# A change to a kernel

A Trainium2 kernel in raw Bass. Each change is traced through the code before it is run; then its result is given, and at the end why.

## The inputs

From the reference program:

~~~python
D_MODEL = 1024
BATCH = 1
SEQ = 256
DEPTH = 1
A_HEADS = 8
A_HEAD_DIM = 64
A_WIDTH = A_HEADS * A_HEAD_DIM
MOBA_BLOCK = 256
MOBA_TOPK = 3
MOBA_Q_CHUNK = 32
B_HEADS = 8
B_NOPE = 64
B_ROPE = 32
B_V = 64
B_WIDTH = B_HEADS * B_V
Q_LORA = 256
KV_LORA = 128
MLA_Q_BLOCK = 128
PEER_HEADS = 8
PEER_NKEYS = 128
PEER_EXPERTS = PEER_NKEYS * PEER_NKEYS
PEER_HALF = 128
PEER_QDIM = 2 * PEER_HALF
PEER_TOPK = 16
PEER_TOKEN_CHUNK = 128
ROPE_THETA = 10000.0
RMS_EPS = 1e-6
IN_WIDTHS = (A_WIDTH, A_WIDTH, A_WIDTH, Q_LORA, KV_LORA, B_ROPE, D_MODEL, D_MODEL)
IN_TOTAL = 3 * A_WIDTH + Q_LORA + KV_LORA + B_ROPE + 2 * D_MODEL
DEPTH_2 = 2
PLE_DIM = 256
N_EVEN = (DEPTH_2 + 1) // 2
N_ODD = DEPTH_2 // 2
A_WIDTH_2 = D_MODEL // 2
A_GROUPS = 4
A_GROUP_DIM = A_WIDTH_2 // A_GROUPS
A_CHUNK = 128
B_HEADS_2 = 4
B_HEAD_DIM = (D_MODEL // 2) // B_HEADS_2
B_WIDTH_2 = B_HEADS_2 * B_HEAD_DIM
B_CONV = 4
B_CHUNK = 64
C_HEADS = 8
C_HEAD_DIM = D_MODEL // (2 * C_HEADS)
Q_BLOCK = 128
def setup_inputs(seed=0):
    out = dict(first_inputs(seed))
    for name, value in second_inputs(seed + 1).items():
        if name != "x":
            out[name + "_2"] = value
    return out
def setup_inputs(seed=0):
    import zlib
    import numpy as np
    out = dict(_drawn_inputs(seed))
    spreads = {}
    factors = {'mix_norm_g': 7.725,
     'q_norm_g': 8.0,
     'kv_norm_g': 8.0,
     'ffn_norm_g': 26.08,
     'gmlp_v_gain_2': 3.643,
     'gdn_a_log_2': 3.092,
     'attn_q_gain_2': 2.991,
     'attn_k_gain_2': 3.301,
     'diff_lambda_2': 5.582,
     'ln_ple_2': 5.002}
    for name, (base, spread) in spreads.items():
        noise = np.random.default_rng([zlib.crc32(name.encode()), seed]).standard_normal(out[name].shape)
        drawn = base * np.exp(spread * noise) if base else spread * noise
        out[name] = __import__('jax').numpy.asarray(drawn.astype(out[name].dtype))
    for name, factor in factors.items():
        out[name] = (out[name] * factor).astype(out[name].dtype)
    return out
~~~

## The kernel

This version passes the check below. Parts that the changes do not touch are left out, as marked.

~~~python
from contextlib import ExitStack
import math
import numpy as np
import concourse.bass as bass
from concourse import mybir
F32 = mybir.dt.float32
F32R = mybir.dt.float32r
BF16 = mybir.dt.bfloat16
FP16 = mybir.dt.float16
U32 = mybir.dt.uint32
I32 = mybir.dt.int32
ACT = mybir.ActivationFunctionType
ALU = mybir.AluOpType
AX_X = mybir.AxisListType.X
P = 128
# ... lines 16 to 26 left out
PE_H, NKEYS, TOPK = 8, 128, 16
# ... lines 28 to 31 left out
GATE = 2.0 ** 15
TURN = [6.28125, 0.00193500518798828125, 2 * math.pi - 6.28125 - 0.00193500518798828125]
D_FF = 4 * D
PLE = 256
LAM_INIT = 0.8 - 0.6 * math.exp(-0.3)
RING = 4
AHEAD = 3
# ... lines 39 to 62 left out
def chunk_plan():
    plan, first = [], {}
    def rows(name, src, blocks, c0, width):
        first[name] = len(plan)
        plan.extend((src, "row", k, c0, width) for k in blocks)
    def cols(name, src, blocks):
        first[name] = len(plan)
# ... lines 70 to 88 left out
    for layer in range(2):
        if layer:
# ... lines 91 to 95 left out
            first["out_o"] = len(plan)
            plan.extend(("w_out_o", "pair", b, 512 * n, D) for n, b in OUT_ORDER)
        first[f"mlp{layer}"] = len(plan)
        for f in range(D_FF // P + 1):
            if f < D_FF // P:
                plan.append((f"w_mlp1_{layer}", "col", f, 0, D))
# ... lines 102 to 105 left out
    return plan, first
PLAN, FIRST = chunk_plan()
GROUPS = ["qk", "vc", "ga", "qup", "kvup", "br_a", "br_b", "wout", "v", "zba", "uv", "out_e",
          "mlp0", "gate0", "ple0", "q1", "k1", "mlp1", "gate1", "ple1"]
U0, V0 = FIRST["u"], FIRST["v"]
HALF = NKEYS // 2
QUAD = 4
BETWEEN = 2180
# ... lines 114 to 119 stand in the diff
LOOPS.update({FIRST[f"mlp{n}"] + MLP_SKIP: MLP_ROUNDS for n in range(2)})
SOLVE = [
    ("a", "kbT", "kT", -1), ("aT", "kT", "kbT", -1),
    ("N2", "N1T", "N1", 1), ("N2T", "N1", "N1T", 1),
    ("Y+", "YT", "N2", 2), ("YT+", "N2", "YT", 2),
# ... lines 125 to 141 left out
    for name, count in signals:
# ... lines 143 to 173 left out
def program(nc, ins, out):
    ctx = ExitStack()
    with ctx:
        base = -(-nc.sbuf_base // 32) * 32
        def at(name, offset, shape, dtype=F32):
            return nc.alloc_sbuf_tensor_at(name, shape, dtype, offset=base + offset)
        sems = {}
        def sem(name):
            name = SHARED.get(name, (name, 0))[0]
            if name not in sems:
                sems[name] = ctx.enter_context(nc.semaphore(name))
            return sems[name]
        def upto(name, value):
            return value + SHARED.get(name, (name, 0))[1]
        KB = 1024
        BIG, HT, MISC = 48 * KB, 176 * KB, 192 * KB
        w_raw = at("w_raw", 0, [P, RING, 1024])
        w_hi = at("w_hi", 16 * KB, [P, RING, 1024], F32R)
        w_lo = at("w_lo", 32 * KB, [P, RING, 1024], F32R)
# ... lines 193 to 247 left out
        def big(name, kb, shape, dtype=F32):
            assert kb * KB + 4 * int(np.prod(shape[1:])) <= 128 * KB, name
            return at(name, BIG + int(kb * KB), shape, dtype)
# ... lines 251 to 275 left out
        sums = big("sums", 119.625, [P, 16, 2])
# ... lines 277 to 279 left out
        act_e = big("act_e", 0, [P, NKEYS, SEQ])
        QPT = big("QPT", 64, [P, 16, SEQ])
        KST = big("KST", 80, [P, 16, NKEYS])
        SC = big("SC", 88, [P, NT, 16, NKEYS])
# ... lines 284 to 290 left out
        tk_pf = big("tk_pf", 115, [P, 2, NT, PE_H, TOPK])
        tk_c = big("tk_c", 117, [P, 256])
        tk_sel = big("tk_sel", 118, [P, 2, NT, PE_H, TOPK])
        tk_e = big("tk_e", 96, [P, PE_H, TOPK, TOPK])
        W_hi = at("W_hi", HT, [P, 4, SEQ], F32R)
# ... lines 296 to 301 stand in the diff
        RB = big("RB", 119, [P, SEQ])
        QKVF = big("QKVF", 9, [P, 12, SEQ])
        UV = big("UV", 21, [P, NT, D])
        Z = big("Z", 29, [P, NT, 512])
        Qt = big("Qt", 33, [P, NT, G_H, P])
# ... lines 307 to 362 left out
        acc = [ctx.enter_context(nc.psum_tensor(f"acc{i}", [P, 512], F32)) for i in range(4)]
        col = [ctx.enter_context(nc.psum_tensor(f"col{i}", [P, 512], F32)) for i in range(2)]
        mb = [ctx.enter_context(nc.psum_tensor(f"mb{i}", [P, 512], F32)) for i in range(2)]
# ... lines 366 to 428 left out
        def used(eng, j, i=0):
            eng.wait_ge(sem(f"used{j % RING}"), upto(f"used{j % RING}", j // RING + i + 1))
        @block.sync
        def _(sp):
            sp.dma_start(X[:, 0, :], x_dram[:, 0, :]).then_inc(sem("x0_in"), 16)
            sp.dma_start(cols[:, :], ins["cols"]).then_inc(sem("cols_in"), 16)
            def load(j, src=None, i=0):
                s = j % RING
                use = j // RING + i
                if j >= RING:
                    sp.wait_ge(sem(f"hi{s}"), upto(f"hi{s}", use))
                    sp.wait_ge(sem(f"lo{s}"), upto(f"lo{s}", use))
                width = PLAN[j][4]
                dst = w_raw[:, s, 0:width]
                if PLAN[j][1] == "pair":
                    dst = dst.rearrange("p (k c) -> p k c", k=2)
                sp.dma_start(dst, src_of(j) if src is None else src).then_inc(sem(f"raw{s}"), 16)
            j = 0
            while j < len(PLAN):
                if j == RING:
                    sp.dma_start(pos_i[:, :], ins["positions"]).then_inc(sem("pos_in"), 16)
                    sp.dma_start(rows_f[:, :], ins["freqs"].to_broadcast([P, N_FREQ])).then_inc(
                        sem("freq_in"), 16)
                if j == FIRST["query"] + 5:
                    sp.wait_ge(sem("ev_wout"), upto("ev_wout", 4))
                    sp.dma_start(KST[:, :, :], ins["sub_keys"]).then_inc(sem("keys_in"), 16)
                if j == FIRST["query"] + 8:
                    sp.wait_ge(sem("ev_wout"), upto("ev_wout", 4))
# ... lines 457 to 476 stand in the diff
                j += 1
            for b in range(4):
                t, c = b // 2, slice((b % 2) * 512, (b % 2 + 1) * 512)
                sp.wait_ge(sem("x_ple1"), upto("x_ple1", b + 1))
                sp.dma_start(out_dram[:, t, c], X[:, t, c]).then_inc(sem("stored"), 16)
            sp.wait_ge(sem("stored"), 64)
            sp.wait_ge(sem("x_spilled"), 16)
        @block.tensor
        def _(pe):
            mm = nc.tensor.matmul
            def hi_in(j, i=0):
                pe.wait_ge(sem(f"hi{j % RING}"), upto(f"hi{j % RING}", j // RING + i + 1))
            def lo_in(j, i=0):
                pe.wait_ge(sem(f"lo{j % RING}"), upto(f"lo{j % RING}", j // RING + i + 1))
            def chunk_in(j, i=0):
                hi_in(j, i)
                lo_in(j, i)
            def row_chunk(j, i, hi, lo, first, last, freed=None, second_half=None, order=range(NT),
# ... lines 495 to 514 left out
                m.then_inc(sem(f"used{s}"), 1)
            def row_group(g, freed, hi=None, lo=None, blocks=None, norm=None, before=None,
                          stream=None, last_by_half=False, **chunk):
                j0 = FIRST[g]
                hi = hi or (lambda k: lambda t: hT_hi[:, k, t * P:(t + 1) * P])
                lo = lo or (lambda k: lambda t: hT_lo[:, k, t * P:(t + 1) * P])
                count = last_of[g] - j0 + 1
# ... lines 522 to 531 left out
            def col_chunk(j, i, bank, norm=None, hi=hT_hi, lo=hT_lo):
# ... lines 533 to 543 left out
                m.then_inc(sem(f"used{s}"), 1)
# ... lines 545 to 598 left out
            def scores(u):
# ... lines 600 to 605 left out
                mm(col[u % 2][:, P:3 * P], q[:, P:2 * P], k, start=True, stop=True).then_inc(
                    sem("scores"), 1)
            def causal_fills(u, probs, done, freed):
# ... lines 609 to 613 left out
                m.then_inc(sem(done), 1)
            def values(u, pt, v, o, done):
                mm(o(0), pt[:, 0:P], v(0), start=True, stop=True)
                mm(o(1), pt[:, P:2 * P], v(0), start=True, stop=False)
                mm(o(1), pt[:, 2 * P:3 * P], v(1), start=False, stop=True).then_inc(sem(done), 1)
# ... lines 619 to 641 left out
            def y_map(br, b, bank, done):
# ... lines 643 to 648 left out
                m.then_inc(sem(done), 1)
            def gate_b(u):
# ... lines 651 to 667 left out
                if kk:
                    m.then_inc(sem(f"used{s}"), 1)
# ... lines 670 to 727 left out
            for n in range(16):
# ... lines 729 to 737 left out
                col_chunk(FIRST["query"] + n, 0, n % 2, norm=T_QUERY if n == 0 else None,
                          hi=hq_hi, lo=hq_lo)
                if n in (5, 8, 12):
                    key_scores((5, 8, 12).index(n))
            def u_chunk(q, r):
                n = r * 4 + q
                if not (isinstance(n, int) and n < 2):
                    pe.wait_ge(sem("u_sum"), n - 1)
                slot = (U0 + q) % RING
                chunk_in(U0 + q, r)
                wh = w_hi[:, slot, :].rearrange("p (k n) -> p k n", k=KD)
                wl = w_lo[:, slot, :].rearrange("p (k n) -> p k n", k=KD)
                both = col[q % 2][:, :].rearrange("p (a s) -> p a s", a=2)
# ... lines 751 to 755 left out
                m.then_inc(sem(f"used{slot}"), 1)
            def gates(s):
                pe.wait_ge(sem("hot"), s + 1)
                if s >= 2:
                    pe.wait_ge(sem("gated"), s - 1)
                for t in range(QUAD):
                    o = mb[s % 2][:, t * P:(t + 1) * P]
# ... lines 763 to 770 stand in the diff
                    pe.wait_ge(sem("W_lo"), n + 1)
                    row_chunk(V0 + q, r, lambda t: hi[:, q, t * P:(t + 1) * P],
                              lambda t: lo[:, q, t * P:(t + 1) * P],
                              first and q == 0, last and q == 3,
                              second_half=(lambda: pe.wait_ge(sem("u_gated"), STEPS))
                              if first and q == 0 else None)
# ... lines 777 to 783 left out
            with pe.Fori(1, LOOPED // 4) as r:
# ... lines 785 to 794 left out
                u_chunk(n % 4, n // 4)
            pe.wait_ge(sem("pk_E"), upto("pk_E", 2))
            for s in range(0, STEPS, 2):
                gates(s)
                gates(s + 1)
# ... lines 800 to 808 stand in the diff
            pe.wait_ge(sem("r_diag"), 1)
            for t in range(NT):
                m = mm(mb[0][:, t * P:(t + 1) * P], ones[:, :], RD[:, t, :], start=True, stop=True)
            m.then_inc(sem("r_row"), 1)
            for n in range(12):
# ... lines 814 to 816 left out
            def token_major():
# ... lines 818 to 822 left out
                for t in range(NT):
                    mm(col[t][:, 0:G_H], masks[:, 2, :], stat[:, 16 + 4 * t:20 + 4 * t], start=True,
# ... lines 825 to 848 left out
            def uv_half(k, t):
# ... lines 850 to 853 left out
                for n, (a, b) in enumerate(splits_of(j)):
                    o, end = acc[2 * t + n][:, 0:b - a], k == KD - 1
# ... lines 856 to 860 left out
                if t:
                    m.then_inc(sem(f"used{s}"), 1)
# ... lines 863 to 883 left out
            def out_half(k, t):
# ... lines 885 to 888 left out
                for n, (a, b) in enumerate(splits_of(j)):
                    o, end = acc[2 * t + n][:, 0:b - a], k == KD - 1
# ... lines 891 to 895 left out
                if t:
                    m.then_inc(sem(f"used{s}"), 1)
# ... lines 898 to 1021 left out
            def gated_projection(layer):
# ... lines 1023 to 1029 left out
                for b in range(4):
                    t, c = b // 2, slice((b % 2) * 512, (b % 2 + 1) * 512)
                    pe.wait_ge(sem(f"ev_gate{layer}"), upto(f"ev_gate{layer}", b + 1))
                    for k in range(PLE // P):
                        s, r, end = (j0 + k) % RING, slice(t * P, (t + 1) * P), k == PLE // P - 1
# ... lines 1035 to 1169 left out
        def _(act):
            f = nc.scalar.activation
            counts = {}
            def then(ins, name):
                counts[name] = counts.get(name, 0) + 1
                ins.then_inc(sem(name), 1)
                act.wait_ge(sem(name), upto(name, counts[name]))
            def split(j, i=0):
                s = j % RING
                act.wait_ge(sem(f"raw{s}"), upto(f"raw{s}", (j // RING + 1 + i) * 16))
                if j >= RING:
                    used(act, j - RING, i)
                w = PLAN[j][4] if j < len(PLAN) else D
                f(w_hi[:, s, 0:w], w_raw[:, s, 0:w], ACT.Copy).then_inc(sem(f"hi{s}"), 1)
            done = [0]
# ... lines 1185 to 1195 left out
            def turned(turn, dst=hT_hi, behind=()):
                for k in range(KD):
                    if k % 2 == 0:
                        act.wait_ge(sem("xnT"), 4 * (turn - (turn > T_EXPERTS)) + k // 2 + 1)
                    f(dst[:, k, :], banks_of(turn)[k // 2][:, (k % 2) * SEQ:(k % 2 + 1) * SEQ],
                      ACT.Copy, scale=gain_of(turn, k)).then_inc(sem("hT_hi"), 1)
# ... lines 1202 to 1211 left out
            halves = lambda m: lambda t, n: m[:, t, n * 512:(n + 1) * 512]
            def stream_hi(name, fills=range(4)):
                for b in fills:
                    act.wait_ge(sem(name + "_T"), upto(name + "_T", b + 1))
                    f(hT_hi[:, 2 * b:2 * b + 2, :].rearrange("p k s -> p (k s)"), mb[b % 2][:, :],
                      ACT.Copy).then_inc(sem(name + "_H"), 1)
# ... lines 1218 to 1245 left out
            for b in range(4):
                act.wait_ge(sem("qa_T"), upto("qa_T", b + 1))
                f(QTA[:, 2 * b:2 * b + 2, :].rearrange("p a s -> p (a s)"), mb[b % 2][:, :],
                  ACT.Copy, scale=-A_DH ** -0.5 if b < 2 else 1.0).then_inc(sem("qa_E"), 1)
# ... lines 1250 to 1254 left out
            def copy_probs(u, dst, full, free, n, signal):
# ... lines 1256 to 1258 left out
                f(dst[:, n % 2, :], mb[n % 2][:, 0:3 * P], ACT.Copy).then_inc(sem(signal), 1)
# ... lines 1260 to 1267 left out
            for u in range(A_H + B_H):
# ... lines 1269 to 1271 left out
                f(Pr[:, u % 2, 0:P], Sm[:, u % 2, 0:P], ACT.Exp, bias=mx[:, u, 0:1], scale=-1.0,
                  accum_out=sums[:, u, 0:1]).then_inc(sem("exp0"), 1)
                f(Pr[:, u % 2, P:3 * P], Sm[:, u % 2, P:3 * P], ACT.Exp, bias=mx[:, u, 1:2],
                  scale=-1.0, accum_out=sums[:, u, 1:2]).then_inc(sem("exp"), 1)
                if u == 1:
                    for n in range(2):
# ... lines 1278 to 1280 left out
                        f(VB[:, 1, 4 * n:4 * n + 4, :], kv[:, :, B_NOPE:], ACT.Copy).then_inc(
# ... lines 1282 to 1290 left out
                if 12 <= u <= 13:
                    b = u - 12
                    act.wait_ge(sem("yA_T"), b + 1)
                    f(yA_hi[:, 2 * b:2 * b + 2, :].rearrange("p k s -> p (k s)"), mb[(u + 1) % 2][:, :],
                      ACT.Copy).then_inc(sem("yA_H"), 1)
# ... lines 1296 to 1308 left out
            def key_scores(b):
                for t in range(NT):
                    act.wait_ge(sem("scT"), 2 * b + t + 1)
                    f(SC[:, t, 4 * b:4 * b + 4, :].rearrange("p a n -> p (a n)"), mb[t][:, :],
                      ACT.Copy, scale=rstd[:, t:t + 1]).then_inc(sem("sc"), 1)
            for n in range(16):
                if n == 3:
                    for k in range(KD):
                        if k % 2 == 0:
                            act.wait_ge(sem("fullT"), k + 2)
                        f(hT_hi[:, k, :], block_of(T_EXPERTS, k), ACT.Copy).then_inc(
# ... lines 1320 to 1324 left out
                f(QPT[:, n, :], col[n % 2][:, 0:SEQ], ACT.Copy).then_inc(sem("qp"), 1)
            def u_chunk(q, r):
                split(U0 + q + AHEAD, r)
                act.wait_ge(sem("u_sum"), r * 4 + q + 1)
                f(act_e[:, r * 4 + q, :], sum_ps[q % 2], ACT.Gelu).then_inc(sem("gelu"), 1)
            def keep_gates(s):
# ... lines 1331 to 1334 left out
                f(act_e[:, known:NKEYS, tok], gate[:, known:NKEYS, :], ACT.Copy).then_inc(
                    sem("gate_kept"), 1)
            def gelu_gated(s):
                n, known = HALF + s, QUAD * (s + 1)
                act.wait_ge(sem("u_sum"), n + 1)
# ... lines 1340 to 1359 left out
            for s in range(STEPS - 1):
# ... lines 1361 to 1363 left out
                split(U0 + HALF + s + AHEAD)
            keep_gates(STEPS - 1)
            gelu_gated(STEPS - 2)
            def first_hi(q):
                f(W0_hi[:, q, :], act_e[:, q, :], ACT.Copy).then_inc(sem("W_hi"), 1)
            act.wait_ge(sem("gated"), STEPS)
            first_hi(0)
            first_hi(1)
            split(U0 + HALF + STEPS - 1 + AHEAD)
            gelu_gated(STEPS - 1)
            def gated_hi(r, q):
                c = 4 * r + q % 4 if q < 4 else 4 * (r + 1) + q % 4
                q, n = q % 4, r if q < 4 else r + 1
                if not (isinstance(c, int) and c < 4):
                    used(act, V0 + q, n - 1)
                f(W_hi[:, q, :], act_e[:, c, :], ACT.Copy).then_inc(sem("W_hi"), 1)
            def v_round(r, count=4):
                for q in range(4):
# ... lines 1382 to 1392 stand in the diff
            row_squares("ev_v", (1,))
            split_to(FIRST["zba"] + 7)
            row_squares("x_final", range(NT))
            split_to(FIRST["qkv_e"] + 1)
            act.wait_ge(sem("r12"), 1)
            for t in range(NT):
                x = f(RD[:, t, :], ident[:, :], ACT.Copy, scale=r12[:, t:t + 1])
# ... lines 1400 to 1403 left out
            for t in range(NT):
                acc_full(act, "zba", 2 * t + 1)
                f(stat[:, 8 * t:8 * t + 8], acc[2 * t + 1][:, 0:8], ACT.Copy,
                  scale=r12[:, t:t + 1]).then_inc(sem("ba"), 1)
            act.wait_ge(sem("sp"), upto("sp", 1))
# ... lines 1409 to 1421 left out
            act.wait_ge(sem("sp"), upto("sp", 2))
# ... lines 1423 to 1451 left out
            def odd_maps(ns):
                for n in ns:
                    act.wait_ge(sem("fT_T"), upto("fT_T", n + 1))
                    f(fT[:, n % 4, n // 4, :, :].rearrange("p h d -> p (h d)"), mb[1][:, :],
                      ACT.Copy).then_inc(sem("fT_A"), 1)
# ... lines 1457 to 1485 left out
            for s, (result, _, _, _) in enumerate(SOLVE):
# ... lines 1487 to 1492 left out
                for t in range(NT):
                    if result in PLAIN:
                        n = NT * s + t
                        act.wait_ge(sem("sv"), n + 1)
                        f(plain[result][:, t, :, :].rearrange("p h f -> p (h f)"),
                          solve_banks[n % 6][:, :], ACT.Copy).then_inc(sem("sv_A"), 1)
# ... lines 1499 to 1505 left out
            def delta_hi(t):
                act.wait_ge(sem("oc_T"), upto("oc_T", 3 + t))
                f(hT_hi[:, 4:8, t * P:(t + 1) * P], mb[t][:, :].rearrange("p (k s) -> p k s", k=4),
                  ACT.Copy).then_inc(sem("oc_H"), 1)
# ... lines 1510 to 1577 left out
            for b in range(4):
                act.wait_ge(sem("qm_T"), upto("qm_T", b + 1))
                f(QKT[:, 2 * b:2 * b + 2, :].rearrange("p a s -> p (a s)"), mb[b % 2][:, :],
                  ACT.Copy).then_inc(sem("qm_E"), 1)
# ... lines 1582 to 1591 left out
            def o1_hi(b, bank):
                act.wait_ge(sem("o1_T"), b + 1)
                f(hT_hi[:, 2 * b:2 * b + 2, :].rearrange("p k s -> p (k s)"), bank[:, :],
                  ACT.Copy).then_inc(sem("o1_H"), 1)
# ... lines 1596 to 1624 left out
        def _(pool):
            g = nc.gpsimd
            counts = {}
            def then(ins, name):
                counts[name] = counts.get(name, 0) + 1
                ins.then_inc(sem(name), 1)
                pool.wait_ge(sem(name), upto(name, counts[name]))
# ... lines 1632 to 1644 left out
            def rest(j, i=0):
                s = j % RING
                pool.wait_ge(sem(f"hi{s}"), upto(f"hi{s}", j // RING + 1 + i))
                if j >= RING:
                    used(pool, j - RING, i)
# ... lines 1650 to 1655 stand in the diff
                causal_mask(causal1, NEG)
                for c, base in ((0, 0), (1, P), (2, 0)):
                    g.iota(dist[:, c * P:(c + 1) * P], [[-1, P]], base=base, channel_multiplier=1,
                           allow_small_or_imprecise_dtypes=True).then_inc(sem("iota"), 1)
                then(g.memset(ones[:, :], 1.0), "ones")
# ... lines 1661 to 1674 left out
                    within(m, size)
                triangle(0, -1, -1, 1)
                triangle(1, -1, 1, -1)
                triangle(2, 0, 1, -1)
                then(g.tensor_tensor(masks[:, 4, :], masks[:, 5, :], masks[:, 3, :], ALU.subtract),
# ... lines 1680 to 1685 stand in the diff
                    sem("wst"), 1)
            then(g.memset(minus_half[:, :], -0.5), "half")
            norms = [0]
            def row_rstd():
                for t in range(NT):
                    r = slice(t, t + 1)
                    pool.wait_ge(sem("ss"), 4 * norms[0] + 2 * t + 2)
                    then(g.tensor_tensor(ms[:, r], ss[:, t, 0:1], ss[:, t, 1:2], ALU.add), "ms")
                    then(g.tensor_scalar(ms[:, r], ms[:, r], EPS, None, ALU.add), "ms")
# ... lines 1695 to 1697 left out
            def rope_cs(heads_=None):
                cs = [ang[:, :, ph, 32:48] for ph in (1, 0)]
                return cs if heads_ is None else [c.unsqueeze(2).to_broadcast([P, NT, heads_, 16])
                                                  for c in cs]
            def rotate_key():
# ... lines 1703 to 1712 left out
                g.tensor_tensor(rk[4], rk[0], rk[1], ALU.subtract).then_inc(sem("rope_k"), 1)
                g.tensor_tensor(rk[5], rk[2], rk[3], ALU.add).then_inc(sem("rope_k"), 1)
                pool.wait_ge(sem("rope_k"), 6)
                for n in range(2):
                    g.tensor_copy(KF[:, :, :, 64 + 16 * n:80 + 16 * n],
                                  rk[4 + n].unsqueeze(2).to_broadcast([P, NT, 8, 16])).then_inc(
                        sem("rope_b"), 1)
            def rotate_queries():
# ... lines 1721 to 1730 left out
                g.tensor_tensor(x1, rq[0], rq[1], ALU.subtract).then_inc(sem("rope_p"), 1)
                pool.wait_ge(sem("rope_p"), 5)
                g.tensor_tensor(x2, rq[2], rq[3], ALU.add).then_inc(sem("rope_q"), 1)
# ... lines 1734 to 1753 left out
            def delta_and_gmlp_maps():
# ... lines 1755 to 1765 left out
                for t in range(NT):
                    for m in range(M_G):
                        i = 4 * t + m
                        x = UV[:, t, 512 + m * P:512 + (m + 1) * P]
                        last = g.tensor_scalar(x, x, gsum[:, i:i + 1], gvar[:, i:i + 1], ALU.add,
# ... lines 1771 to 1781 left out
            while j < len(PLAN):
# ... lines 1783 to 1792 left out
                for layer in range(2):
                    if j == FIRST[f"gate{layer}"]:
                        row_rstd()
                        have_rstd(pool, R_MLP[layer])
                        g.tensor_tensor(rsq, rstd[:, :], rstd[:, :], ALU.mult).then_inc(
# ... lines 1798 to 1803 stand in the diff
                    with pool.Fori(0, LOOPS[j]) as i:
                        for q in range(4):
                            rest(j + q, i)
                    j += 4 * LOOPS[j]
                    continue
# ... lines 1809 to 1838 left out
        def _(dve):
            v = nc.vector
            counts = {}
            def then(ins, name="dve"):
                counts[name] = counts.get(name, 0) + 1
                ins.then_inc(sem(name), 1)
                dve.wait_ge(sem(name), upto(name, counts[name]))
# ... lines 1846 to 1857 left out
            def turned(turn, hi=hT_hi, lo=hT_lo, behind=()):
                for k in range(KD):
                    if k % 2 == 0:
                        dve.wait_ge(sem("hT_hi"), KD * turn + k + 2)
                    v.scalar_tensor_tensor(
# ... lines 1863 to 1865 left out
                        op0=ALU.mult, op1=ALU.subtract).then_inc(sem("hT"), 1)
                    if k in behind:
                        early_lo(behind.index(k))
            def stream_T(name, fills=range(4)):
                for b in fills:
                    dve.wait_ge(sem(name + "_H"), upto(name + "_H", b + 1))
                    k = slice(2 * b, 2 * b + 2)
                    v.tensor_tensor(hT_lo[:, k, :].rearrange("p k s -> p (k s)"), mb[b % 2][:, :],
                                    hT_hi[:, k, :].bitcast(F32).rearrange("p k s -> p (k s)"),
                                    ALU.subtract).then_inc(sem(name + "_E"), 1)
# ... lines 1876 to 1909 left out
            def early_lo(j):
                s, w = j % RING, PLAN[j][4]
                dve.wait_ge(sem(f"hi{s}"), upto(f"hi{s}", j // RING + 1))
                if j >= RING:
                    used(dve, j - RING)
                v.tensor_tensor(w_lo[:, s, 0:w], w_raw[:, s, 0:w], w_hi[:, s, 0:w].bitcast(F32),
                                ALU.subtract).then_inc(sem(f"lo{s}"), 1)
# ... lines 1917 to 2026 left out
            halves = [(t, n) for n in range(2) for t in range(NT)]
            gated = {}
# ... lines 2029 to 2067 left out
            for k in range(KD):
                if k % 2 == 0:
                    dve.wait_ge(sem("hT_hi"), KD * T_EXPERTS + k + 2)
                v.tensor_tensor(hT_lo[:, k, :], block_of(T_EXPERTS, k),
                                hT_hi[:, k, :].bitcast(F32), ALU.subtract).then_inc(sem("hT"), 1)
            summed = [0]
            def both_halves():
# ... lines 2075 to 2078 left out
                v.tensor_reduce(sum_ps[n % 2], col[n % 2][:, :].rearrange("p (a s) -> p s a", a=2),
                                AX_X, ALU.add).then_inc(sem("u_sum"), 1)
# ... lines 2081 to 2114 left out
            first = first_ps.rearrange("p (t h a) -> p t h a", t=NT, h=PE_H)
# ... lines 2116 to 2142 left out
            done = {}
            for m in range(2):
                for t in range(NT):
# ... lines 2146 to 2149 left out
                    def in_turn(ops):
                        for p, hs in enumerate(parts):
                            room(352)
                            if p in done:
                                dve.wait_ge(sem("dve"), done[p])
# ... lines 2155 to 2207 left out
            def apply_gates(s):
# ... lines 2209 to 2212 left out
                dve.wait_ge(sem("gate_kept"), s + 1)
                dve.wait_ge(sem("gelu"), known)
                e = act_e[:, 0:known, tok]
                v.tensor_tensor(e, gate[:, 0:known, :], e, ALU.mult).then_inc(sem("gated"), 1)
            def merge(s):
                dve.wait_ge(sem("gelu"), HALF + s + 1)
                dve.wait_ge(sem("gate_kept"), s + 1)
                dve.wait_ge(sem("gated"), s + 1)
# ... lines 2221 to 2223 left out
            def gated_lo(c, q, hi=W_hi, lo=W_lo):
                dve.wait_ge(sem("W_hi"), c + 1)
                v.tensor_tensor(lo[:, q, :], act_e[:, c, :], hi[:, q, :].bitcast(F32),
                                ALU.subtract).then_inc(sem("W_lo"), 1)
# ... lines 2228 to 2235 left out
            for s in range(STEPS):
                if s:
                    both_halves()
                if s + 2 < STEPS:
# ... lines 2240 to 2243 left out
                if s + 2 < STEPS:
                    second_hot(s + 2)
            gated_lo(0, 0, W0_hi, W0_lo)
            gated_lo(1, 1, W0_hi, W0_lo)
            both_halves()
            merge(STEPS - 1)
            def weight_lo(j, i):
                s = j % RING
                dve.wait_ge(sem(f"hi{s}"), upto(f"hi{s}", j // RING + 1 + i))
# ... lines 2253 to 2267 stand in the diff
            dve.wait_ge(sem("rows_in"), 16)
            for t in range(NT):
                have_rstd(dve, R_LAST, t)
                for h in range(2):
                    c = slice(h * 512, (h + 1) * 512)
# ... lines 2273 to 2282 left out
            then(v.tensor_tensor(th(sp_x), th(sp_a), over(rows[:, R_DT:R_DT + 4], [P, NT, 4], 1),
                                 ALU.add))
            then(v.tensor_scalar(sp_e, sp_x, -1.0, None, ALU.mult))
            then(v.tensor_tensor(sp_e, sp_e, sp_x, ALU.min), "sp")
            def softplus():
                dve.wait_ge(sem("sp_exp"), upto("sp_exp", 1))
                then(v.tensor_scalar(sp_u, sp_e, 1.0, None, ALU.add), "sp")
# ... lines 2290 to 2426 left out
            def delta_lo(t):
                dve.wait_ge(sem("oc_H"), upto("oc_H", 3 + t))
                s = slice(t * P, (t + 1) * P)
                v.tensor_tensor(hT_lo[:, 4:8, s], mb[t][:, :].rearrange("p (k s) -> p k s", k=4),
                                hT_hi[:, 4:8, s].bitcast(F32), ALU.subtract).then_inc(
# ... lines 2432 to 2688 left out
~~~

## The check

Each version is built for the chip and then run in the instruction-level simulator with its race detector on. The run must end, and the outputs must be finite and agree with the reference within bounds. A version can fail by a data race, a semaphore race, a deadlock, NaN or inf, wrong values, a read of memory that it has not written, or a refusal by the build. The simulator fills memory that was never written with NaN and refuses most reads of bytes that still belong to an earlier tile.

## Change 1, to the kernel above

~~~diff
--- before.py
+++ after.py
@@ -114,6 +114,8 @@
 FILLED_AT = HALF - 4
 STEPS = SEQ // QUAD
 LOOPED = HALF - 4
+PAIRED, UNPAIRED = 6, NKEYS // 4 - 1
+PAIRS_V = UNPAIRED - PAIRED
 MLP_SKIP = 3
 MLP_ROUNDS = (D_FF // P - 2) // 2
 LOOPS = {U0: NKEYS // 4, V0: NKEYS // 4}
@@ -296,6 +298,14 @@
         W_lo = at("W_lo", HT + 12 * KB, [P, 4, SEQ], F32R)
         XB = at("XB", HT + 4 * KB, [P, NT, D])
         rows = big("rows", 0, [P, R_ALL])
+        VT_hi = big("VT_hi", 0, [P, 4, 512], F32R)
+        VT_lo = big("VT_lo", 8, [P, 4, 512], F32R)
+        VS = big("VS", 16, [P, 4, P])
+        VS_hi = big("VS_hi", 18, [P, 4, P], F32R)
+        VS_lo = big("VS_lo", 20, [P, 4, P], F32R)
+        VE = big("VE", 16, [P, 512])
+        SUMS_OVER = 22
+        VT = at("VT", HT + 4 * KB, [P, 4, 512])
         hq_hi = big("hq_hi", 0, [P, KD, SEQ], F32R)
         hq_lo = big("hq_lo", 8, [P, KD, SEQ], F32R)
         RD = big("RD", 93, [P, NT, P])
@@ -457,20 +467,27 @@
                     sp.dma_start(x_spill, X[:, :, :]).then_inc(sem("x_spilled"), 16)
                 if j == FIRST["zba"]:
                     used(sp, V0 + 1)
+                    sp.wait_ge(sem("T_lo"), 2 * PAIRS_V)
                     sp.wait_ge(sem("x_spilled"), 16)
                     sp.dma_start(XB[:, :, :], x_spill).then_inc(sem("x_back"), 16)
                     sp.wait_ge(sem("gate"), STEPS)
                     sp.dma_start(WST[:, :, :], ins["gmlp_w"]).then_inc(sem("wst_in"), 16)
                     sp.wait_ge(sem("W_lo"), ROWS_OVER)
+                    sp.wait_ge(sem("paired"), PAIRS_V)
                     sp.dma_start(rows[:, :], ins["rows"].to_broadcast([P, R_ALL])).then_inc(
                         sem("rows_in"), 16)
                 if j in LOOPS:
-                    with sp.Fori(0, LOOPS[j]) as i:
+                    looped = PAIRED + 1 if j == V0 else LOOPS[j]
+                    with sp.Fori(0, looped) as i:
                         for q in range(4):
                             name, kind, b = PLAN[j + q][:3]
                             n = i * (PLAN[j + 4 + q][2] - b) + b
                             src = ins[name][n] if kind == "col" else ins[name][bass.ds(n * P, P), :]
                             load(j + q, src, i)
+                    for i in range(looped, LOOPS[j]):
+                        sp.wait_ge(sem("t_sum"), 3 * (i - PAIRED))
+                        for q in range(4):
+                            load(j + 4 * i + q)
                     j += 4 * LOOPS[j]
                     continue
                 load(j)
@@ -763,8 +780,38 @@
                     mm(o, hot2[:, s % 2, t, :], hot1_hi[:, s % 2, t, :], start=True, stop=False)
                     m = mm(o, hot2[:, s % 2, t, :], hot1_lo[:, s % 2, t, :], start=False, stop=True)
                 m.then_inc(sem("gate"), 1)
-            def v_round(r, first=False, last=False):
-                for q in range(4):
+            def v_pair(r, first=False, last=False):
+                s0, s1 = V0 % RING, (V0 + 1) % RING
+                a, b = slice(0, 512), slice(512, 1024)
+                def product(o, hi, lo, b_hi, b_lo, begin=False, end=False):
+                    mm(o[:, :], hi, b_hi, start=begin, stop=False)
+                    mm(o[:, :], hi, b_lo, start=False, stop=False)
+                    return mm(o[:, :], lo, b_hi, start=False, stop=end)
+                if first:
+                    pe.wait_ge(sem("u_sum"), NKEYS)
+                    pe.wait_ge(sem("gated"), STEPS)
+                    pe.wait_ge(sem("gate_kept"), STEPS)
+                pe.wait_ge(sem("W_hi"), r * 4 + 2)
+                pe.wait_ge(sem("W_lo"), r * 4 + 2)
+                chunk_in(V0, r)
+                product(col[0], W_hi[:, 0, 0:P], W_lo[:, 0, 0:P], w_hi[:, s0, a], w_lo[:, s0, a],
+                        first, last).then_inc(sem(f"used{s0}"), 1)
+                chunk_in(V0 + 1, r)
+                product(acc[0], W_hi[:, 1, 0:P], W_lo[:, 1, 0:P], w_hi[:, s1, a], w_lo[:, s1, a])
+                pe.wait_ge(sem("S_hi"), r - (PAIRED - 1))
+                pe.wait_ge(sem("S_lo"), r - (PAIRED - 1))
+                product(acc[1], VS_hi[:, 3, :], VS_lo[:, 3, :], w_hi[:, s1, b],
+                        w_lo[:, s1, b]).then_inc(sem(f"used{s1}"), 1)
+                for i, (o, n, t) in enumerate(((col[1], 1, 1), (mb[1], 0, 0), (mb[0], 2, 2))):
+                    if i % 2 == 0:
+                        pe.wait_ge(sem("T_hi"), r * 2 - (2 * PAIRED - 1 - i // 2))
+                        pe.wait_ge(sem("T_lo"), r * 2 - (2 * PAIRED - 1 - i // 2))
+                    product(o, VS_hi[:, n, :], VS_lo[:, n, :], VT_hi[:, t, :], VT_lo[:, t, :],
+                            first, last)
+                product(acc[2], W_hi[:, 1, P:2 * P], W_lo[:, 1, P:2 * P], VT_hi[:, 3, :],
+                        VT_lo[:, 3, :]).then_inc(sem("paired"), 1)
+            def v_round(r, first=False, last=False, chunks=range(4)):
+                for q in chunks:
                     n = r * 4 + q
                     hi, lo = (W0_hi, W0_lo) if first and q < 2 else (W_hi, W_lo)
                     pe.wait_ge(sem("W_hi"), n + 1)
@@ -800,9 +847,16 @@
                 u_chunk(s % 4, (HALF + s) // 4)
                 u_chunk((s + 1) % 4, (HALF + s + 1) // 4)
             v_round(0, first=True)
-            with pe.Fori(1, NKEYS // 4 - 1) as r:
+            with pe.Fori(1, PAIRED) as r:
                 v_round(r)
-            v_round(NKEYS // 4 - 1, last=True)
+            v_pair(PAIRED, first=True)
+            v_round(PAIRED, chunks=(2, 3))
+            with pe.Fori(PAIRED + 1, UNPAIRED - 1) as r:
+                v_pair(r)
+                v_round(r, chunks=(2, 3))
+            v_pair(UNPAIRED - 1, last=True)
+            v_round(UNPAIRED - 1, chunks=(2, 3))
+            v_round(UNPAIRED, last=True)
             raw_T(T_EVEN, "ev_v")
             row_group("zba", "ev_v", norm=T_EVEN)
             pe.wait_ge(sem("ones"), 1)
@@ -1382,11 +1436,41 @@
                     split(V0 + q + AHEAD, r)
                     if q < count:
                         gated_hi(r, q + 2)
+            def next_pair(r, first=False):
+                j, s = V0 + 4, V0 % RING
+                act.wait_ge(sem(f"raw{s}"), upto(f"raw{s}", (j // RING + 1 + r) * 16))
+                used(act, j - RING, r)
+                f(w_hi[:, s, 0:512], w_raw[:, s, 0:512], ACT.Copy).then_inc(sem(f"hi{s}"), 1)
+                split(j + 1, r)
+                if first:
+                    used(act, V0 + 1, r)
+                    act.wait_ge(sem("W_lo"), SUMS_OVER)
+                else:
+                    act.wait_ge(sem("paired"), r - (PAIRED - 1))
+                f(W_hi[:, 0:2, :], act_e[:, bass.ds(r * 4 + 4, 2), :], ACT.Copy).then_inc(
+                    sem("W_hi"), 2)
+                act.wait_ge(sem("s_sum"), r * 3 - 3 * (PAIRED - 2))
+                f(VS_hi[:, :, :], VS[:, :, :], ACT.Copy).then_inc(sem("S_hi"), 1)
+                for i in range(2):
+                    act.wait_ge(sem("t_sum"), r * 3 - (3 * PAIRED - 4 - 2 * i))
+                    f(VT_hi[:, 2 * i:2 * i + 2, :], VT[:, 2 * i:2 * i + 2, :], ACT.Copy).then_inc(
+                        sem("T_hi"), 1)
+            def paired_round(r, first=False):
+                split(V0 + AHEAD, r)
+                gated_hi(r, 2)
+                gated_hi(r, 3)
+                next_pair(r, first)
+                split(V0 + 6, r)
             act.wait_ge(sem("u_gated"), STEPS)
             v_round(0)
-            with act.Fori(1, NKEYS // 4 - 1) as r:
+            with act.Fori(1, PAIRED - 1) as r:
                 v_round(r)
-            v_round(NKEYS // 4 - 1, count=2)
+            paired_round(PAIRED - 1, first=True)
+            with act.Fori(PAIRED, UNPAIRED - 1) as r:
+                paired_round(r)
+            act.wait_ge(sem("paired"), PAIRS_V)
+            v_round(UNPAIRED - 1)
+            v_round(UNPAIRED, count=2)
             done[0] = FIRST["zba"] + AHEAD
             row_squares("ev_v", (0,))
             turned(T_EVEN)
@@ -1650,6 +1734,38 @@
                 w = PLAN[j][4]
                 g.tensor_tensor(w_lo[:, s, 0:w], w_raw[:, s, 0:w], w_hi[:, s, 0:w].bitcast(F32),
                                 ALU.subtract).then_inc(sem(f"lo{s}"), 1)
+            def sums(r, first=False):
+                c = r * 4 + 4
+                a = [act_e[:, c, :].rearrange("p (a s) -> p a s", a=2),
+                     act_e[:, bass.ds(c, 2), P:2 * P], act_e[:, c, 0:P], act_e[:, c + 1, 0:P]]
+                g.tensor_tensor(VS[:, 0:2, :], a[0], a[1], ALU.subtract).then_inc(sem("s_sum"), 1)
+                s0, s1 = V0 % RING, (V0 + 1) % RING
+                for q, s in enumerate((s0, s1)):
+                    pool.wait_ge(sem(f"raw{s}"),
+                                 upto(f"raw{s}", ((V0 + 4 + q) // RING + 1 + r) * 16))
+                if not first:
+                    pool.wait_ge(sem("T_lo"), r * 2 - 2 * (PAIRED - 1))
+                done = r * 3 - 3 * (PAIRED - 1)
+                halves = w_raw[:, :, :].rearrange("p r (n c) -> p (r n) c", n=2)
+                b11, b22 = 2 * s0, 2 * s1 + 1
+                g.tensor_tensor(VT[:, 0:2, :], halves[:, b22:b11 + 1:b11 - b22, :],
+                                halves[:, b11 + 1, :].unsqueeze(1).to_broadcast([P, 2, 512]),
+                                ALU.add).then_inc(sem("t_sum"), 1)
+                pool.wait_ge(sem("t_sum"), done + 1)
+                pool.wait_ge(sem("s_sum"), done + 1)
+                g.tensor_tensor(VT[:, 2, :], VT[:, 1, :], halves[:, b22, :], ALU.add).then_inc(
+                    sem("t_sum"), 1)
+                g.tensor_tensor(VS[:, 2, :], VS[:, 1, :], a[2], ALU.subtract).then_inc(
+                    sem("s_sum"), 1)
+                pool.wait_ge(sem("t_sum"), done + 2)
+                pool.wait_ge(sem("s_sum"), done + 2)
+                g.tensor_tensor(VT[:, 3, :], VT[:, 2, :], halves[:, b22 - 1, :], ALU.add).then_inc(
+                    sem("t_sum"), 1)
+                g.tensor_tensor(VS[:, 3, :], VS[:, 2, :], a[3], ALU.add).then_inc(sem("s_sum"), 1)
+            def paired_round(r, first=False):
+                sums(r, first)
+                pool.wait_ge(sem("S_lo"), r - (PAIRED - 2))
+                rest(V0 + AHEAD, r)
             def block_masks():
                 pool.wait_ge(sem("gate"), STEPS)
                 used(pool, V0 + 1)
@@ -1680,6 +1796,7 @@
                      "masks")
                 then(g.tensor_tensor(masks[:, 5, :], ones[:, :], masks[:, 5, :], ALU.subtract),
                      "masks")
+            def gmlp_weights():
                 pool.wait_ge(sem("wst_in"), 16)
                 g.affine_select(out=WST[:, :, :], in_=WST[:, :, :], compare_op=ALU.is_ge, fill=0.0,
                                 base=0, pattern=[[0, M_G], [1, P]], channel_multiplier=-1).then_inc(
@@ -1798,6 +1915,11 @@
                             sem("rsq"), 1)
                 if j == V0 + AHEAD:
                     block_masks()
+                    pool.wait_ge(sem("W_lo"), SUMS_OVER)
+                    paired_round(PAIRED - 1, first=True)
+                    with pool.Fori(PAIRED, UNPAIRED - 1) as r:
+                        paired_round(r)
+                    gmlp_weights()
                     j = FIRST["zba"] + AHEAD
                     continue
                 if j in LOOPS and j != V0:
@@ -2253,15 +2375,59 @@
                 used(dve, j - RING, i)
                 v.tensor_tensor(w_lo[:, s, :], w_raw[:, s, :], w_hi[:, s, :].bitcast(F32),
                                 ALU.subtract).then_inc(sem(f"lo{s}"), 1)
-            with dve.Fori(0, NKEYS // 4 - 1) as r:
+            def v_round(r):
                 for q in range(4):
                     gated_lo(r * 4 + q + 2, (q + 2) % 4)
                     weight_lo(V0 + q + AHEAD, r)
+            def paired_round(r):
+                gated_lo(r * 4 + 2, 2)
+                gated_lo(r * 4 + 3, 3)
+                j, s = V0 + 4, V0 % RING
+                dve.wait_ge(sem(f"hi{s}"), upto(f"hi{s}", j // RING + 1 + r))
+                used(dve, j - RING, r)
+                v.tensor_tensor(w_lo[:, s, 0:512], w_raw[:, s, 0:512], w_hi[:, s, 0:512].bitcast(F32),
+                                ALU.subtract).then_inc(sem(f"lo{s}"), 1)
+                weight_lo(j + 1, r)
+                dve.wait_ge(sem("W_hi"), r * 4 + 6)
+                v.tensor_tensor(W_lo[:, 0:2, :], act_e[:, bass.ds(r * 4 + 4, 2), :],
+                                W_hi[:, 0:2, :].bitcast(F32), ALU.subtract).then_inc(sem("W_lo"), 2)
+                dve.wait_ge(sem("S_hi"), r - (PAIRED - 2))
+                v.tensor_tensor(VS_lo[:, :, :], VS[:, :, :], VS_hi[:, :, :].bitcast(F32),
+                                ALU.subtract).then_inc(sem("S_lo"), 1)
+                for i in range(2):
+                    dve.wait_ge(sem("T_hi"), r * 2 - (2 * PAIRED - 3 - i))
+                    n = slice(2 * i, 2 * i + 2)
+                    v.tensor_tensor(VT_lo[:, n, :], VT[:, n, :], VT_hi[:, n, :].bitcast(F32),
+                                    ALU.subtract).then_inc(sem("T_lo"), 1)
+                weight_lo(V0 + 6, r)
+            def pair_sums():
+                dve.wait_ge(sem("paired"), PAIRS_V)
+                dve.wait_ge(sem("x_back"), 16)
+                def add(src, t, n, sign):
+                    c = slice(n * 512, (n + 1) * 512)
+                    then(v.scalar_tensor_tensor(out=XB[:, t, c], in0=src[:, :], scalar=sign / GATE,
+                                                in1=XB[:, t, c], op0=ALU.mult, op1=ALU.add))
+                then(v.tensor_copy(VE[:, :], col[0][:, :]))
+                add(col[0], 0, 0, 1.0)
+                then(v.tensor_tensor(VE[:, :], mb[0][:, :], VE[:, :], ALU.add))
+                add(VE, 0, 1, -1.0)
+                add(col[1], 0, 1, 1.0)
+                add(col[1], 1, 1, 1.0)
+                then(v.tensor_tensor(VE[:, :], mb[1][:, :], VE[:, :], ALU.add))
+                add(VE, 1, 0, 1.0)
+                add(VE, 1, 1, -1.0)
+            with dve.Fori(0, PAIRED - 1) as r:
+                v_round(r)
+            paired_round(PAIRED - 1)
+            with dve.Fori(PAIRED, UNPAIRED - 1) as r:
+                paired_round(r)
+            v_round(UNPAIRED - 1)
             for q in range(4):
                 if q < 2:
                     gated_lo(NKEYS - 2 + q, q + 2)
+                if q == 1:
+                    pair_sums()
                 weight_lo(V0 + q + AHEAD, NKEYS // 4 - 1)
-            dve.wait_ge(sem("x_back"), 16)
             residual("v", XB, 1.0 / GATE)
             dve.wait_ge(sem("ev_v"), upto("ev_v", 4))
             turned(T_EVEN)
~~~

### Trace

1. Hunks in order.
 - Constants: PAIRED = 6, UNPAIRED = 128/4 - 1 = 31, PAIRS_V = 25.
 - Buffers: VT_hi, VT_lo, VS, VS_hi, VS_lo and VE inside the bytes of `act_e`; VT on the bytes of XB.
 - SP: `zba` loads wait for `T_lo` 50 and `paired` 25; V rounds 7..31 are unrolled with a `t_sum` wait.
 - PE: `v_pair`, on banks acc[0..2], col[0..1], mb[0..1]; `v_round` gains `chunks`.
 - ACT: `next_pair`, `paired_round`. Pool: `sums`, `paired_round`, and `gmlp_weights` split from the masks. DVE: `paired_round`, `pair_sums`.

2. Algebra. With W chunk 0 = (a11, a21), chunk 1 = (a12, a22), w slots = (b11, b12), (b21, b22): `a[0]` minus `a[1]` gives VS0 = a11-a21, VS1 = a21-a22; then VS2 = VS1-a11, VS3 = VS2+a12. VT0 = b22+b12, VT1 = b11+b12, VT2 = VT1+b22, VT3 = the sum of all four. This is Winograd's form with a12, a22, b12, b21 negated. It needs
 C11 = a11b11 + a12b21;
 C12 = -(a11b11+VS2VT2) + VS1VT1 + VS3b22;
 C21 = a11b11+VS2VT2+VS0VT0 + a22VT3;
 C22 = -(a11b11+VS2VT2+VS0VT0) + VS1VT1.
 PE puts a12b21 in acc[0], VS3b22 in acc[1], a22VT3 in acc[2], a11b11 in col[0], VS1VT1 in col[1], VS0VT0 in mb[1], VS2VT2 in mb[0]. Check C22's cross term a21b12: VS2VT2 gives +1, VS0VT0 gives -1, so zero from the negated sum; VS1VT1 gives +1. Correct. `pair_sums` adds col[0] to (0,0), minus VE to (0,1), col[1] to (0,1) and (1,1), then plus VE to (1,0) and minus VE to (1,1), as required.

3. Slice `halves[:, b22:b11+1:b11 - b22, :]`. For s0 = 3, s1 = 0: b11 = 6, b22 = 1, slice 1:7:5 gives 1 and 6, that is b22 and b11. With s0 = 0 it would give one element. V0 % RING depends on the left-out plan lines, so this stays open; the expression fits only s0 = 3.

4. Space. `act_e` is 128*256*4 = 128 KiB, chunk c at kilobyte c. VT_hi covers chunks 0-7, VT_lo 8-15, VS 16-17, VS_hi 18-19, VS_lo 20-21: 22 chunks, equal to `SUMS_OVER`. DVE's `v_round(4)` does chunks 18..21, so `W_lo` reaches 22 before DVE's `paired_round(5)`. Pool and ACT wait for that value; DVE's own VS_lo and VT_lo writes follow `S_hi`/`T_hi`. No live chunk is overwritten.

5. Are pair counts consistent? PE pairs: 6, then 7..29, then 30, so 25. ACT, DVE and Pool prepare r = 5, then 6..29, also 25, each preparing pair r+1. `t_sum` and `s_sum` end at 75, `T_lo` at 50.
 - r = 5: Pool `done` = 0. ACT waits `s_sum` 15-12 = 3, `t_sum` 1 and 3. DVE waits `S_hi` 1, `T_hi` 5*2-9 = 1 and 2.
 - PE pair 6: `S_hi` 1, `T_hi` 12-11 = 1, then 2. Operands with t = 1, 0 need the first, t = 2, 3 the second.
 - r = 17: ACT waits `s_sum` 39, `t_sum` 37 and 39; 13 calls of three have run.
 - Pair 30: `S_hi` 25, `T_hi` 49 and 50.
 All met.

6. Reuse of W_hi and W_lo. Pair r releases `used{s1}` before its last product reads W_hi[:,1,P:2P]. Can ACT overwrite it early? For r >= 6 `act.wait_ge(sem("paired"), r - (PAIRED - 1))` precedes the write; before ACT's `v_round(30)` there is `act.wait_ge(sem("paired"), PAIRS_V)`. DVE's W_lo follows the new `W_hi`. For r = 5 `used(act, V0 + 1, r)` covers an ordinary round. VS_hi and VT_hi lie behind the same wait.

7. `W_hi` count. The Trainium skill's overview says compute semaphores increment by 1; here ACT and DVE add 2. Whether the builder limits this is not printed. As a count, 4r+6 after round r matches PE's `r * 4 + 2` for the next pair and DVE's `r * 4 + 6`. The refusal risk stays small but open.

8. VS and VT reuse. Pool's next `sums` writes VS only after `S_lo` r-4 (1 after r = 5), which follows ACT's read. VT's first write waits `T_lo` 2r-10 = 2 at r = 6. Pool reading its own VT and VS is ordered by the `t_sum` and `s_sum` waits done+1 and done+2.

9. w_raw reuse. `sums(5)` reads round 6's slots after their `raw` waits. SP's load of round 7 waits `t_sum` 3*(7-6) = 3; round 31's waits 75, after `sums(29)` has read round 30. Rounds up to 6 overwrite only unpaired rounds. Slot s0 is split on 512 columns only, and PE reads just half `a` of it in a pair.

10. `lo` of slot (V0+3): DVE signals r = 0..4, Pool 5..29, DVE 30 and 31. A semaphore race? Pool's `rest` waits `used` of the previous chunk, which PE signals after waiting for that chunk's `lo`. `weight_lo` at r = 30 likewise. Ordered at both handovers.

11. Deadlock at r = 5: Pool withholds `rest(V0+3, 5)` until `S_lo` 1; PE's round 5 fourth chunk needs it. `S_lo` needs `S_hi`, which needs `used` of V0 and V0+1 in round 5, both before the fourth chunk. At r = 6, `paired` 1 needs only preparation from r = 5 and the fourth chunk of round 5. The same shape repeats.

12. Tail. DVE's `pair_sums` stands in the final loop and waits `x_back`. SP issues that load after round 31's loads (which need round 30's `lo`, already made by `v_round(30)` and earlier) and `T_lo` 50. `paired` 25 is behind by then. WST now comes after `T_lo` 50, so Pool waiting for `wst_in` before its pair loop would have hung; `gmlp_weights()` is called after that loop. No cycle.

13. XB over VT: HT+4 to HT+12 KiB, 8 KiB each, between W_hi and W_lo. `T_lo` 50 follows ACT's, DVE's and Pool's last accesses. `rows` waits `paired` 25. VE, at 16-18 KiB, replaces VS after the last `S_lo`; QKVF starts at 9 KiB, which suggests `rows` stays below, though R_ALL is not printed.

14. PSUM. Pair 6 starts col and mb after `u_sum` 128, `gated` and `gate_kept` 64, so the earlier readers are done. Each product covers one full 512-column bank; `start=first` on col[0], col[1], mb[1] and mb[0] gives them one group each through pair 30. acc[0..2] continue the group opened by round 0. The Trainium skill states that `first_mm` clears only its own bank's bits, so the groups do not disturb each other. DVE reads these four banks after `paired` 25, while PE's later rounds use acc; `raw_T` waits on `ev_v`, signalled by `residual` after `pair_sums`.

15. Operand legality. Pool reads and writes SBUF only, which the skill requires. DVE's adds take one PSUM input at most, and VE with XB are both full-height SBUF tensors. Seven new semaphores join an unprinted total; the skill gives 256.

16. Weighing: the algebra, counts and reuse close. The riskiest access is the overwrite of W_hi[:,1] after the early `used`, closed by the `paired` waits. What remains is unseen: V0's slot, the increment of 2, and the semaphore total. A pass is forecast.

Verdict before the run: it passes the check (chance of passing: 80 in 100).

### Result

The version passed the check. It also gave the right result on a Trainium2 chip.

## Why change 1 passed

A near version deadlocked:

~~~text
DeadlockException: Deadlock detected!
simulate(): machine quiescent with 39 timeline(s) still parked — deadlock:
  core 0 I-10258: parked on SemWait { wait: SyncWait { sync_type: semaphore, id: 124, ant_name: Some("wst_in"), wait_mode: sem_ge_imm, wait_value: Some(16), wait_reg: None }, receive_overhead_ns: 35 }
  core 0 I-13281: parked on SemWait { wait: SyncWait { sync_type: semaphore, id: 163, ant_name: Some("S_hi"), wait_mode: sem_ge_imm, wait_value: Some(1), wait_reg: None }, receive_overhead_ns: 7 }
[cut]
~~~

From that version to this one (the hunks that bear on the fault; 4 others are left out):

~~~diff
--- before.py
+++ after.py
@@ -1802,4 +1797,5 @@
                 then(g.tensor_tensor(masks[:, 5, :], ones[:, :], masks[:, 5, :], ALU.subtract),
                      "masks")
+            def gmlp_weights():
                 pool.wait_ge(sem("wst_in"), 16)
                 g.affine_select(out=WST[:, :, :], in_=WST[:, :, :], compare_op=ALU.is_ge, fill=0.0,
@@ -1921,9 +1917,8 @@
                     block_masks()
                     pool.wait_ge(sem("W_lo"), SUMS_OVER)
-                    gate_sums(PAIRED)
                     paired_round(PAIRED - 1, first=True)
-                    with pool.Fori(PAIRED, UNPAIRED - 2) as r:
+                    with pool.Fori(PAIRED, UNPAIRED - 1) as r:
                         paired_round(r)
-                    paired_round(UNPAIRED - 2, last=True)
+                    gmlp_weights()
                     j = FIRST["zba"] + AHEAD
                     continue
~~~

The likeliest break was Pool's wait for `wst_in`. SP starts that DMA only when it reaches `FIRST["zba"]`, after all V loads and, now, after `sp.wait_ge(sem("T_lo"), 2 * PAIRS_V)`, which is 50. Rounds 7 to 31 of the loads also wait for `t_sum`, from 3 to 75. Only Pool's `sums` raises `t_sum` and `s_sum`. The version passes because `pool.wait_ge(sem("wst_in"), 16)` sits in `gmlp_weights()`, called after Pool's pair loop.

In the near version that wait still ended `block_masks()`, ahead of the first pair sums. The message shows I-10258 parked on `wst_in` for 16 and I-13281 on `S_hi` for 1. By this version's lines ACT raises `S_hi` only after `s_sum` reaches 3, so nothing could move: Pool waited for SP, and SP, at its load of round 6's fourth chunk, for the `lo` that Pool gives in `rest(V0 + AHEAD, r)` at r = 5. Both DVE's and PE's first `S_hi` wait is for 1, but PE's comes after round 5's fourth chunk, which needs that same `lo`, so I-13281 is DVE's.

Before the change Pool went from `block_masks()` straight to `FIRST["zba"] + AHEAD` and gave the V rounds nothing after that wait, so the same wait closed no cycle. The rule, from the code: an engine must not wait for a signal that depends on its own later work. The near diff's other edits (the dropped `gate_sums(PAIRED)`, the pair loop's new bounds, and the four hunks not printed) were not run apart from this one.

The trace in hindsight. Step 12 decided it: WST now follows `T_lo` 50, "so Pool waiting for `wst_in` before its pair loop would have hung", which is what the near version did. It could have added that SP would stop sooner, at its load of round 6's fourth chunk, which waits for the `lo` of round 5's fourth chunk, given by Pool's `rest(V0 + AHEAD, r)` at r = 5. Recounted: 25 pairs, `t_sum` 75, `T_lo` 50, `W_lo` 22, and all four Winograd blocks agree with the code.

The pass settles step 7's increment of 2 and the seven added semaphores of step 15, for this build. Step 3 rested on the left-out plan for `V0 % RING`; right values point to slot 3. Step 13's remark on `rows` ("suggests") was a guess, and step 14 rested on the unprinted body of `raw_T`.

To carry over. When a change makes an engine a producer inside a loop, check every wait that engine meets before that loop: if the awaited DMA is issued behind waits that only the loop's own signals meet, as `wst_in` is here, the wait must move after the loop or the DMA ahead of those waits.
